# Moving one weight-remainder split per expert block from Vector to GpSimd, with earlier loads of the final gain and down biases

A Trainium2 kernel in raw Bass, reviewed for correctness before it was run.

## The reference

~~~python
import math
import jax, jax.numpy as jnp
from jax import lax
import numpy as np
D_MODEL = 1024
BATCH = 1
SEQ = 512
DEPTH = 1
HEAD_DIM = 64
DIFF_HEADS = 4
DIFF_VDIM = 2 * HEAD_DIM
DIFF_WIDTH = DIFF_HEADS * DIFF_VDIM
DIL_HEADS = 4
DIL_WIDTH = DIL_HEADS * HEAD_DIM
DIL_WINDOWS = (128, 512, 2048)
DIL_DILATIONS = (1, 4, 16)
DIL_NKEYS = DIL_WINDOWS[0] // DIL_DILATIONS[0] + 1
MEM_HEADS = 4
MEM_WIDTH = MEM_HEADS * HEAD_DIM
N_MEM = 256
D_MIX = DIFF_WIDTH + DIL_WIDTH + MEM_WIDTH
C_DIFF_Q = 0
C_DIFF_K = C_DIFF_Q + DIFF_WIDTH
C_DIFF_V = C_DIFF_K + DIFF_WIDTH
C_DIL_Q = C_DIFF_V + DIFF_WIDTH
C_DIL_K = C_DIL_Q + DIL_WIDTH
C_DIL_V = C_DIL_K + DIL_WIDTH
C_MEM_Q = C_DIL_V + DIL_WIDTH
D_IN = C_MEM_Q + MEM_WIDTH
Q_BLOCK = 128
DIL_Q_BLOCK = 64
N_EXPERTS = 32
TOP_K = 4
D_FF = D_MODEL
SWIGLU_ALPHA = 1.702
SWIGLU_LIMIT = 7.0
MOE_BLOCK = 256
NORM_EPS = 1e-5
kernel_name = "hymba_diff_dilated_mem_moe_block"
def rms_norm(x, g):
    xf = x.astype(jnp.float32)
    y = xf * lax.rsqrt(jnp.mean(xf * xf, axis=-1, keepdims=True) + NORM_EPS)
    return (y * g.astype(jnp.float32)).astype(x.dtype)
def alibi_slopes():
    n = DIFF_HEADS + DIL_HEADS
    s = 2.0 ** (-8.0 * (jnp.arange(n, dtype=jnp.float32) + 1.0) / n)
    return s[0::2], s[1::2]
def dilated_distances():
    r = jnp.array(DIL_DILATIONS, dtype=jnp.int32)
    return jnp.arange(DIL_NKEYS, dtype=jnp.int32)[None, :] * r[:, None]
def split_heads(t, n_heads, d):
    b, s, _ = t.shape
    return t.reshape(b, s, n_heads, d).transpose(0, 2, 1, 3)
def merge_heads(t):
    b, h, s, d = t.shape
    return t.transpose(0, 2, 1, 3).reshape(b, s, h * d)
def diff_attention(q1, q2, k1, k2, v, slopes, lam):
    b, h, s, dh = q1.shape
    scale = dh ** -0.5
    kpos = jnp.arange(s)
    def block(i):
        start = i * Q_BLOCK
        qb1 = lax.dynamic_slice_in_dim(q1, start, Q_BLOCK, axis=2)
        qb2 = lax.dynamic_slice_in_dim(q2, start, Q_BLOCK, axis=2)
        qpos = start + jnp.arange(Q_BLOCK)
        dist = qpos[:, None] - kpos[None, :]
        causal = dist >= 0
        bias = -slopes[:, None, None] * dist.astype(jnp.float32)
        def probs(qb, k):
            sc = jnp.einsum('bhqd,bhkd->bhqk', qb, k).astype(jnp.float32) * scale + bias
            return jax.nn.softmax(jnp.where(causal, sc, -jnp.inf), axis=-1)
        a = probs(qb1, k1) - lam * probs(qb2, k2)
        return jnp.einsum('bhqk,bhkd->bhqd', a.astype(v.dtype), v)
    o = lax.map(block, jnp.arange(s // Q_BLOCK))
    return o.transpose(1, 2, 0, 3, 4).reshape(b, h, s, v.shape[-1])
def dilated_attention(q, k, v, slopes):
    b, h, s, dh = q.shape
    scale = dh ** -0.5
    dist = dilated_distances()
    bias = -slopes[:, None, None, None] * dist.astype(jnp.float32)
    def block(i):
        start = i * DIL_Q_BLOCK
        qb = lax.dynamic_slice_in_dim(q, start, DIL_Q_BLOCK, axis=2)
        qpos = start + jnp.arange(DIL_Q_BLOCK)
        kidx = qpos[:, None, None] - dist[None]
        valid = kidx >= 0
        kidx = jnp.maximum(kidx, 0)
        kg = jnp.take(k, kidx, axis=2, mode='clip')
        vg = jnp.take(v, kidx, axis=2, mode='clip')
        sc = jnp.einsum('bhqd,bhqnkd->bhqnk', qb, kg).astype(jnp.float32) * scale + bias
        sc = jnp.where(valid, sc, -jnp.inf)
        m = jnp.max(sc, axis=-1, keepdims=True)
        p = jnp.exp(sc - m)
        denom = jnp.sum(p, axis=-1)
        o = jnp.einsum('bhqnk,bhqnkd->bhqnd', p.astype(v.dtype), vg).astype(jnp.float32) / denom[..., None]
        w = jax.nn.softmax(m[..., 0] + jnp.log(denom), axis=-1)
        return jnp.einsum('bhqn,bhqnd->bhqd', w, o)
    o = lax.map(block, jnp.arange(s // DIL_Q_BLOCK))
    return o.transpose(1, 2, 0, 3, 4).reshape(b, h, s, dh)
def memory_attention(q, mk, mv):
    scale = q.shape[-1] ** -0.5
    sc = jnp.einsum('bhsd,bhmd->bhsm', q, mk).astype(jnp.float32) * scale
    a = jax.nn.softmax(sc, axis=-1)
    return jnp.einsum('bhsm,bhmd->bhsd', a.astype(mv.dtype), mv)
def moe_ffn(h, w_router, b_router, w_gu, b_gu, w_dn, b_dn):
    b, s, d = h.shape
    t = b * s
    xf = h.reshape(t, d)
    logits = (xf @ w_router + b_router).astype(jnp.float32)
    top_v, top_e = lax.top_k(logits, TOP_K)
    gates = jax.nn.softmax(top_v, axis=-1)
    n_assign = t * TOP_K
    e_flat = top_e.reshape(-1)
    g_flat = gates.reshape(-1)
    tok_flat = jnp.arange(n_assign, dtype=jnp.int32) // TOP_K
    order = jnp.argsort(e_flat, stable=True)
    e_sorted = e_flat[order]
    counts = jnp.bincount(e_flat, length=N_EXPERTS)
    padded = (counts + MOE_BLOCK - 1) // MOE_BLOCK * MOE_BLOCK
    pad_end = jnp.cumsum(padded)
    pad_start = pad_end - padded
    start = jnp.cumsum(counts) - counts
    rank = jnp.arange(n_assign, dtype=jnp.int32) - start[e_sorted]
    dest = pad_start[e_sorted] + rank
    n_blocks = -(-n_assign // MOE_BLOCK) + N_EXPERTS
    n_rows = n_blocks * MOE_BLOCK
    row_tok = jnp.zeros((n_rows,), jnp.int32).at[dest].set(tok_flat[order])
    row_gate = jnp.zeros((n_rows,), jnp.float32).at[dest].set(g_flat[order])
    block_expert = jnp.minimum(
        jnp.searchsorted(pad_end, jnp.arange(n_blocks) * MOE_BLOCK, side='right'), N_EXPERTS - 1)
    xb = xf[row_tok].reshape(n_blocks, MOE_BLOCK, d)
    def expert_block(args):
        xe, e = args
        gu = xe @ w_gu[e] + b_gu[e]
        gate = jnp.minimum(gu[..., 0::2], SWIGLU_LIMIT)
        up = jnp.clip(gu[..., 1::2], -SWIGLU_LIMIT, SWIGLU_LIMIT)
        act = (up + 1.0) * (gate * jax.nn.sigmoid(gate * SWIGLU_ALPHA))
        return act @ w_dn[e] + b_dn[e]
    yb = lax.map(expert_block, (xb, block_expert))
    out = jnp.zeros((t, d), jnp.float32).at[row_tok].add(
        yb.reshape(n_rows, d).astype(jnp.float32) * row_gate[:, None])
    return out.reshape(b, s, d).astype(h.dtype)
def setup_inputs(seed: int = 0) -> dict:
    key = jax.random.key(seed)
    ks = jax.random.split(key, 18)
    f32 = jnp.float32
    def nrm(k, shape, scale):
        return jax.random.normal(k, shape, f32) * scale
    return {
        "x": nrm(ks[0], (BATCH, SEQ, D_MODEL), 1.0),
        "mem": nrm(ks[1], (BATCH, N_MEM, D_MODEL), 1.0),
        "attn_norm_g": 1.0 + nrm(ks[2], (DEPTH, D_MODEL), 0.02),
        "mem_norm_g": 1.0 + nrm(ks[3], (DEPTH, D_MODEL), 0.02),
        "w_in": nrm(ks[4], (DEPTH, D_MODEL, D_IN), D_MODEL ** -0.5),
        "diff_lambda_qk": nrm(ks[5], (DEPTH, 4, HEAD_DIM), 0.1),
        "diff_subln_g": 1.0 + nrm(ks[6], (DEPTH, DIFF_VDIM), 0.02),
        "w_mem_kv": nrm(ks[7], (DEPTH, D_MODEL, 2 * MEM_WIDTH), D_MODEL ** -0.5),
        "w_out": nrm(ks[8], (DEPTH, D_MIX, D_MODEL), D_MIX ** -0.5),
        "ffn_norm_g": 1.0 + nrm(ks[9], (DEPTH, D_MODEL), 0.02),
        "w_router": nrm(ks[10], (DEPTH, D_MODEL, N_EXPERTS), D_MODEL ** -0.5),
        "b_router": nrm(ks[11], (DEPTH, N_EXPERTS), 0.01),
        "w_gate_up": nrm(ks[12], (DEPTH, N_EXPERTS, D_MODEL, 2 * D_FF), D_MODEL ** -0.5),
        "b_gate_up": nrm(ks[13], (DEPTH, N_EXPERTS, 2 * D_FF), 0.01),
        "w_down": nrm(ks[14], (DEPTH, N_EXPERTS, D_FF, D_MODEL), D_FF ** -0.5),
        "b_down": nrm(ks[15], (DEPTH, N_EXPERTS, D_MODEL), 0.01),
        "final_norm_g": 1.0 + nrm(ks[16], (D_MODEL,), 0.02),
    }
def reference(x, mem, attn_norm_g, mem_norm_g, w_in, diff_lambda_qk, diff_subln_g, w_mem_kv,
              w_out, ffn_norm_g, w_router, b_router, w_gate_up, b_gate_up, w_down, b_down,
              final_norm_g):
    b, s, _ = x.shape
    diff_slopes, dil_slopes = alibi_slopes()
    for l in range(DEPTH):
        h = rms_norm(x, attn_norm_g[l])
        p = h @ w_in[l]
        lam_init = 0.8 - 0.6 * math.exp(-0.3 * l)
        lv = diff_lambda_qk[l].astype(jnp.float32)
        lam = jnp.exp(jnp.sum(lv[0] * lv[1])) - jnp.exp(jnp.sum(lv[2] * lv[3])) + lam_init
        dq = p[..., C_DIFF_Q:C_DIFF_K].reshape(b, s, DIFF_HEADS, 2, HEAD_DIM).transpose(0, 2, 3, 1, 4)
        dk = p[..., C_DIFF_K:C_DIFF_V].reshape(b, s, DIFF_HEADS, 2, HEAD_DIM).transpose(0, 2, 3, 1, 4)
        dv = split_heads(p[..., C_DIFF_V:C_DIL_Q], DIFF_HEADS, DIFF_VDIM)
        o_diff = diff_attention(dq[:, :, 0], dq[:, :, 1], dk[:, :, 0], dk[:, :, 1], dv, diff_slopes, lam)
        o_diff = rms_norm(o_diff, diff_subln_g[l]) * (1.0 - lam_init)
        o_diff = merge_heads(o_diff.astype(x.dtype))
        lq = split_heads(p[..., C_DIL_Q:C_DIL_K], DIL_HEADS, HEAD_DIM)
        lk = split_heads(p[..., C_DIL_K:C_DIL_V], DIL_HEADS, HEAD_DIM)
        lvv = split_heads(p[..., C_DIL_V:C_MEM_Q], DIL_HEADS, HEAD_DIM)
        o_dil = merge_heads(dilated_attention(lq, lk, lvv, dil_slopes).astype(x.dtype))
        mq = split_heads(p[..., C_MEM_Q:D_IN], MEM_HEADS, HEAD_DIM)
        mkv = rms_norm(mem, mem_norm_g[l]) @ w_mem_kv[l]
        mk = split_heads(mkv[..., :MEM_WIDTH], MEM_HEADS, HEAD_DIM)
        mv = split_heads(mkv[..., MEM_WIDTH:], MEM_HEADS, HEAD_DIM)
        o_mem = merge_heads(memory_attention(mq, mk, mv).astype(x.dtype))
        mix = jnp.concatenate([o_diff, o_dil, o_mem], axis=-1)
        x = x + mix @ w_out[l]
        x = x + moe_ffn(rms_norm(x, ffn_norm_g[l]), w_router[l], b_router[l],
                        w_gate_up[l], b_gate_up[l], w_down[l], b_down[l])
    return rms_norm(x, final_norm_g)
_drawn_inputs = setup_inputs
def setup_inputs(seed=0):
    import zlib
    import numpy as np
    out = dict(_drawn_inputs(seed))
    spreads = {}
    factors = {'mem_norm_g': 6.366,
     'b_gate_up': 23.871,
     'b_down': 27.567,
     'final_norm_g': 8.171,
     'diff_lambda_qk': 3.029,
     'diff_subln_g': 6.07,
     'ffn_norm_g': 3.053,
     'b_router': 4.22}
    for name, (base, spread) in spreads.items():
        noise = np.random.default_rng([zlib.crc32(name.encode()), seed]).standard_normal(out[name].shape)
        drawn = base * np.exp(spread * noise) if base else spread * noise
        out[name] = __import__('jax').numpy.asarray(drawn.astype(out[name].dtype))
    for name, factor in factors.items():
        out[name] = (out[name] * factor).astype(out[name].dtype)
    return out
~~~

## The kernel before

This version passed the check below.

Parts that the change does not touch are left out, as marked.

~~~python
import math
from contextlib import ExitStack
import numpy as np
import concourse.bass as bass
from concourse import mybir
F32 = mybir.dt.float32
F32R = mybir.dt.float32r
I32 = mybir.dt.int32
U32 = mybir.dt.uint32
ALU = mybir.AluOpType
ACT = mybir.ActivationFunctionType
AX_X = mybir.AxisListType.X
P = 128
D = 1024
KT = D // P
S = 512
NT = S // P
MEM = 256
DH = 64
HEADS = 4
DIL = ((128, 1), (512, 4), (2048, 16))
E = 32
TOPK = 4
FF = 1024
LIMIT = 7.0
ALPHA = 1.702
SIG_LIMIT = 1.0 / (1.0 + math.exp(-ALPHA * LIMIT))
EPS = 1e-5
LAM_INIT = 0.8 - 0.6 * math.exp(-0.3 * 0)
SCALE = DH ** -0.5
NEG = -1e30
UC = 512
HALF = KT // 2 * UC
PHASE_A_UNITS = 8
MAX_BLOCKS = 48
MAX_LOOPS = MAX_BLOCKS - 1
NO_ROW = 2 * TOPK * S
NARROW = 14
NARROW_ROWS = P // 2
FIRST_WHOLE = 2
LOOP_FROM = 2 * NARROW + 2
C_IDENT, C_TRI, C_ONES, C_IOTA = 0, P, 2 * P, 3 * P
C_TOK = 4 * P
C_FIRST = C_TOK + NT
C_NOT_FIRST = C_FIRST + 2 * NT
C_ORDER = C_NOT_FIRST + E
C_WIDE_AT = C_ORDER + E
C_NARROW_AT = C_WIDE_AT + MAX_BLOCKS
C_EXPERT = C_NARROW_AT + MAX_BLOCKS
N_CONST = C_EXPERT + 1
# ... lines 51 to 86 left out
def hymba_layer(nc, x, mem, attn_norm_g, mem_norm_g, w_in, diff_lambda_qk, diff_subln_g, w_mem_kv,
# ... lines 88 to 92 left out
    h_dram = nc.dram_tensor("normed_rows", (S, D), F32).ap()
    y_dram = nc.dram_tensor("expert_rows", (TOPK * S, D), F32).ap()
    bias_dram = nc.dram_tensor("split_biases", (P, FF), F32).ap()
# ... lines 96 to 104 left out
    with ExitStack() as ctx:
        def sb(name, shape, dt):
            return ctx.enter_context(nc.sbuf_tensor(name, shape, dt))
        def sem(name):
            return ctx.enter_context(nc.semaphore(name))
# ... lines 110 to 112 left out
        R = sb("turned", [P, 2 * KT * S], F32R)
        F = sb("arena", [P, 15360], F32)
# ... lines 115 to 119 left out
        gu_psum = ctx.enter_context(nc.psum_tensor("gu_bank", [P, 4 * 512], F32))
        psum = [gu_psum[:, i * 512:(i + 1) * 512] for i in range(4)]
        turn_psum = ctx.enter_context(nc.psum_tensor("turn_bank", [P, 2 * 512], F32))
        psum += [turn_psum[:, i * 512:(i + 1) * 512] for i in range(2)]
        end_psum = ctx.enter_context(nc.psum_tensor("bank", [P, 2 * 512], F32))
# ... lines 125 to 224 left out
        bias_in, bias_parts = F[:, 6144:6144 + FF], F[:, 5120:5120 + FF]
        b_dn = F[:, 12288:12288 + D]
        gates_turned = F[:, 13312:13312 + P]
        last_hot = F[:, 13568:13568 + S].rearrange("p (t s) -> p t s", t=NT)
# ... lines 229 to 233 left out
        up_t, sig_t = F[:, 7168:8192], F[:, 8192:9216]
        g_final = F[:, 11264:12288]
        back = raw[:, 0:NT, :]
        third = [raw[:, 4 + t // 2, t % 2 * D:(t % 2 + 1) * D] for t in range(NT)]
        fourth = [F[:, d0:d0 + D] for d0 in (4096, 5120, 7168, 8192)]
        scaled = back[:, 2, D:2 * D]
# ... lines 240 to 246 left out
        turned_rows = end_psum[:, :].rearrange("p (k s) -> p k s", k=KT)
        gains_turned, gains_ready = sem("gains_turned"), sem("gains_ready")
        const_in, gains_in, mem_in, x_in, pos_in, lam_in_s = (
            sem(n) for n in ("const_in", "gains_in", "mem_in", "x_in", "pos_in", "lam_in_s"))
        raw_in = [sem(f"raw_in{i}") for i in range(6)]
        hi_ready, lo_ready, half_used = sem("hi_ready"), sem("lo_ready"), sem("half_used")
        dve_seq = sem("dve_seq")
        squares, x_squares, last_square = sem("squares"), sem("x_squares"), sem("last_square")
        normed = sem("normed")
        turn_in, turn_hi, turn_lo = sem("turn_in"), sem("turn_hi"), sem("turn_lo")
        proj_in, proj_out = sem("proj_in"), sem("proj_out")
        lam_dots, lam_exp, lam_ready = sem("lam_dots"), sem("lam_exp"), sem("lam_ready")
        sc_ready, max_done, exp_done, prob_ready = (
            sem(n) for n in ("sc_ready", "max_done", "exp_done", "prob_ready"))
        pt_in, pt_out, mix_lo, pv_done, high_done, out_done, rows_normed = (
            sem(n) for n in ("pt_in", "pt_out", "mix_lo", "pv_done", "high_done", "out_done", "rows_normed"))
        x_again, wo_in, wo_done = [sem(f"x_again{i}") for i in range(2)], sem("wo_in"), sem("wo_done")
        rows_out = sem("rows_out")
        router_in, g_row_in = sem("router_in"), sem("g_row_in")
        ht_in, ht_act, ht_dve, lg_in, z_out = (sem(n) for n in ("ht_in", "ht_act", "ht_dve", "lg_in", "z_out"))
        w_rt_ready, top_ready, gates_e = sem("w_rt_ready"), sem("top_ready"), sem("gates_e")
        first_ready, first_in, exp_in, exp_ready, past_ready = (
            sem(n) for n in ("first_ready", "first_in", "exp_in", "exp_ready", "past_ready"))
        gather_go, scatter_go = sem("gather_go"), sem("scatter_go")
        chosen_ready, rank_in, hot_ready, tab_in, tab_ready = (
            sem(n) for n in ("chosen_ready", "rank_in", "hot_ready", "tab_in", "tab_ready"))
        bias_in_s, bias_ready = sem("bias_in_s"), sem("bias_ready")
        idx_ready, h_in, y_sent = (sem(n) for n in ("idx_ready", "h_in", "y_sent"))
        xtp_done, xhi_ready, xlo_ready = sem("xtp_done"), sem("xhi_ready"), sem("xlo_ready")
        atp_done, ahi_ready, alo_ready = sem("atp_done"), sem("ahi_ready"), sem("alo_ready")
        x_kept = sem("x_kept")
        ones_ready, bias_saved, bias_now_in = sem("ones_ready"), sem("bias_saved"), sem("bias_now_in")
        map_ready, map_in, map_out, part_in, part_added = (
            sem(n) for n in ("map_ready", "map_in", "map_out", "part_in", "part_added"))
        gu_done, up_ready, prod_ready, sig_ready, act_ready = (
            sem(n) for n in ("gu_done", "up_ready", "prod_ready", "sig_ready", "act_ready"))
        y_free = sem("y_free")
        gu_low_in, gu_folded, y_low_in, y_folded = (sem(n) for n in ("gu_low_in", "gu_folded", "y_low_in", "y_folded"))
        gu_half, up_half, prod_half, sig_half = (sem(n) for n in ("gu_half", "up_half", "prod_half", "sig_half"))
        gf_in, fin_sum, fin_out, tail_go = sem("gf_in"), sem("fin_sum"), sem("fin_out"), sem("tail_go")
        row_zero, last_hot_ready, norm_ready, scaled_ready, fin_act = (
            sem(n) for n in ("row_zero", "last_hot_ready", "norm_ready", "scaled_ready", "fin_act"))
        pair_back = [sem(f"pair_back{t}") for t in range(NT)]
        third_back = [sem(f"third_back{t}") for t in range(NT)]
        last_back = [sem(f"last_back{t}") for t in range(NT)]
        out_sent = sem("out_sent")
        tasks = attention_tasks()
        real = {t: i for i, t in enumerate(t for t in tasks if t and t[0] != "mix")}
        turned = {t: i for i, t in enumerate(t for t in tasks if t)}
        by_turn = list(turned)
        NR, NTURN = len(real), len(turned)
        LAG_T, LAG_V = 2, 3
        STEPS = len(tasks) + LAG_V
        def task(i):
            return tasks[i] if 0 <= i < len(tasks) else None
        def is_real(t):
            return t is not None and t[0] != "mix"
        def n_keys(t):
            return MEM if t[0] == "mem" else P * (t[2] + 1)
        N_DIFF = HEADS * NT
        def turned_part(mix, t):
# ... lines 308 to 310 left out
        TILES = [(0, MEM, True, 0, 0), (0, MEM, True, P, 0), (0, MEM, False, MEM, 0), (0, MEM, False, MEM, P)]
        for u in (1, 2, 3, 4):
            TILES += [(u, 512, False, 0, t * P) if u == 3 else (u, S, True, t * P, 0) for t in range(NT)]
        TILES += [(5, 256, False, 0, t * P) for t in range(NT)] + [(5, S, True, 256 + j * P, 0) for j in range(2)]
        N_IN = len(TILES)
        N_DENSE = 13
        TILES = [t + (all(other[0] != t[0] for other in TILES[n + 1:]),) for n, t in enumerate(TILES)]
        OUTS = [(2, 0), (0, 1), (3, 0), (1, 1), (2, 1), (3, 1)]
        OUTS = [(0, 0, 0), (1, 0, 0), (0, 0, 1), (1, 0, 1)] + [(t, k, c) for t, k in OUTS for c in range(2)]
        OUT_STEPS = (19, 20, 21, 22, 24, 26, 28, 29, 30, 31, 32, 33, 36, 37, 39, 40)
        TWO_STEPS = (22, 24, 26)
        FIRST_OUT = OUT_STEPS[0]
        X1_DONE = [OUTS.index((t, 1, 1)) + 1 for t in range(NT)]
        TWO_PARTS = (16, 17, 18)
        EARLY_FILL = (17, 18, 21) + tuple(range(22, 34)) + (36, 37)
        FILL = {i: [] for i in range(FIRST_OUT)}
# ... lines 327 to 339 left out
        DONE = {i + 1: [f[:2] for f in fills if f[2] != 0] for i, fills in FILL.items()}
        SPLIT_HI = {5: 10, 7: 11, 13: 12, 18: 13, 21: 14, 25: 15}
        HOME_FREE = {12: 10, 13: 11, 14: 12, 15: 12, 18: 14, 19: 15, 20: 14, 21: 13}
        LAST_PV = STEPS - 1
        ALL_STEPS = LAST_PV + 6
# ... lines 345 to 374 left out
        GU, DN = KT, KT // 2
# ... lines 376 to 379 left out
        def _(sp):
# ... lines 381 to 388 left out
            for half in range(1, 2 * PHASE_A_UNITS):
                if half >= 4:
                    sp.wait_ge(lo_ready, half - 3)
                first_phase(half)
                if half == 3:
# ... lines 394 to 398 left out
            def gate_up(e, k, i, free=None):
                if free is not None:
                    sp.wait_ge(lo_ready, free)
                sp.dma_start(raw[:, i % 6, :].rearrange("p (e n) -> p e n", e=1),
                             gu_dram[bass.ds(e, 1), :, k, :]
                             .rearrange("e p n -> p e n")).then_inc(raw_in[i % 6], 16)
            def down(e, j, i, free):
                sp.wait_ge(lo_ready, free)
                sp.dma_start(raw[:, i % 6, :].rearrange("p (k n) -> p k n", k=2),
                             dn_dram[bass.ds(e, 1), :, 2 * j:2 * j + 2, :]
# ... lines 409 to 422 left out
            sp.wait_ge(exp_ready, 1)
            loops = sp.value_load(loops_i[0:1, :], min_val=E - 1, max_val=MAX_LOOPS)
            with sp.Fori(1, loops + 1) as b:
                before, e = (sp.value_load(exp_i[0:1, bass.ds(b + i, 1)], min_val=0, max_val=E - 1)
                             for i in (-1, 0))
                for k in range(GU):
                    gate_up(e, k, GU + k, b * 12 + (7 + k))
                for j in range(DN):
                    down(before, j, 2 * GU + j, b * 12 + (7 + GU + j))
            e = sp.value_load(exp_i[0:1, bass.ds(loops, 1)], min_val=0, max_val=E - 1)
            for j in range(DN):
                down(e, j, GU + j, loops * 12 + (19 + j))
            early, later = sp.snap(loops * 16 + 16), sp.snap(loops * 16 + 32)
            split = [sp.snap(loops * 12 + (23 + n)) for n in range(6)]
            sp.wait_ge(y_sent, early)
            sp.sem_inc(tail_go, 1)
            for t in range(NT):
                sp.wait_ge(lo_ready, split[t])
                sp.dma_start(back[:, t, :].rearrange("p (r d) -> p r d", r=2), y_tiles[t][:, 0:2, :]).then_inc(pair_back[t], 16)
            sp.wait_ge(lo_ready, split[5])
            sp.sem_inc(tail_go, 1)
            sp.wait_ge(y_sent, later)
            for t in range(NT):
# ... lines 446 to 457 left out
        def _(pool):
            for i, g in enumerate((attn_norm_g, mem_norm_g, ffn_norm_g)):
                pool.dma_start(gain_rows[i * KT:(i + 1) * KT, :], g.rearrange("o (k p) -> (o k) p", p=P)).then_inc(gains_in, 16)
            pool.dma_start(gain_rows[3 * KT:, :], diff_subln_g).then_inc(gains_in, 16)
            pool.dma_start(lam_in, diff_lambda_qk.to_broadcast([P, 4, DH])).then_inc(lam_in_s, 16)
            pool.wait_ge(turn_lo, 2 * KT)
            for g in range(2):
# ... lines 465 to 469 left out
            pool.dma_start(bias_dram, bias_parts).then_inc(bias_saved, 16)
            pool.wait_ge(max_done, N_DIFF)
            pool.dma_start(w_rt, w_router[0].rearrange("(k p) e -> p k e", p=P)).then_inc(router_in, 16)
            pool.dma_start(b_rt, b_router.to_broadcast([P, E])).then_inc(router_in, 16)
            pool.wait_ge(max_done, real[("dil", 1, NT - 1)] + 1)
            pool.dma_start(g_row, ffn_norm_g.to_broadcast([P, D])).then_inc(g_row_in, 16)
            pool.wait_ge(normed, 6 + 2)
            pool.dma_start(h_dram[P:2 * P, :], xn[:, 1, :]).then_inc(y_sent, 16)
            pool.wait_ge(rows_out, 16 * (NT - 1))
            pool.wait_ge(y_sent, 16)
            pool.wait_ge(xtp_done, 1)
            def bias_rows_of(e):
                for c in range(4):
                    pool.dma_start(bias_now[c * E:c * E + 2, :].unsqueeze(1),
                                   bias_rows[:, e, c // 2, c % 2, :]).then_inc(bias_now_in, 16)
            pool.wait_ge(bias_saved, 16)
            pool.wait_ge(half_used, 16)
            bias_rows_of(slice(0, 1))
            pool.wait_ge(exp_ready, 1)
            loops = pool.value_load(loops_i[0:1, :], min_val=E - 1, max_val=MAX_LOOPS)
            def gather(column, n):
                n = n if isinstance(n, int) else pool.snap(n)
                pool.tensor_copy(idx_gather, tok_i[:, column]).then_inc(idx_ready, 1)
                pool.wait_ge(idx_ready, n)
                pool.sem_inc(gather_go, 1)
                pool.indirect_dma_start(h_row, None, h_dram,
                                        bass.IndirectOffsetOnAxis(idx_gather, 0),
                                        bounds_check=S - 1, oob_is_err=False).then_inc(h_in, 16)
            pool.wait_ge(tab_ready, 1)
            gather(slice(1, 2), 1)
            pool.tensor_copy(idx_scatter, y_row_i[:, bass.ds(loops, 1)]).then_inc(idx_ready, 1)
            pool.wait_ge(idx_ready, 2)
            pool.wait_ge(row_zero, 2)
            pool.indirect_dma_start(y_dram, bass.IndirectOffsetOnAxis(idx_scatter, 0), y_row, None,
                                    bounds_check=TOPK * S - 1, oob_is_err=False).then_inc(y_sent, 16)
            def scatter(b, n_idx):
                copied, rows, sent = pool.snap(n_idx), pool.snap(b + 2), pool.snap(b * 16 + 32)
                pool.wait_ge(y_sent, sent)
                pool.tensor_copy(idx_scatter, y_row_i[:, bass.ds(b, 1)]).then_inc(idx_ready, 1)
                pool.wait_ge(idx_ready, copied)
                pool.wait_ge(y_free, rows)
                pool.sem_inc(scatter_go, 1)
                pool.indirect_dma_start(y_dram, bass.IndirectOffsetOnAxis(idx_scatter, 0), y_row, None,
                                        bounds_check=TOPK * S - 1, oob_is_err=False).then_inc(y_sent, 16)
            def bias_of_block(b):
                bias_rows_of(bass.ds(pool.value_load(exp_i[0:1, bass.ds(b, 1)], min_val=0, max_val=E - 1), 1))
            pool.wait_ge(xtp_done, 2)
            gather(slice(2, 3), 3)
            pool.wait_ge(gu_done, 1)
            bias_of_block(1)
            def steps(first, end):
                with pool.Fori(first, end) as b:
                    pool.wait_ge(xtp_done, b + 1)
                    gather(bass.ds(b + 1, 1), b * 2)
                    bias_of_block(b)
                    scatter(b - 2, b * 2 + 1)
            steps(2, LOOP_FROM)
            pool.dma_start(g_final, final_norm_g.unsqueeze(0).to_broadcast([P, D])).then_inc(gf_in, 16)
            for t in range(NT):
                pool.dma_start(b_dn[t * E:(t + 1) * E, :], b_down[0]).then_inc(gf_in, 16)
            steps(LOOP_FROM, loops)
            pool.wait_ge(xtp_done, loops + 1)
            bias_of_block(loops)
            scatter(loops - 2, loops * 2)
            scatter(loops - 1, loops * 2 + 1)
            pool.wait_ge(y_sent, loops * 16 + 32)
            pool.wait_ge(h_in, loops * 16)
        @block.scalar
        def _(a):
            def hi(half, home, raw_ap, raw_sem, value, halves=1):
                a.wait_ge(raw_sem, value)
                if not isinstance(half, int):
                    a.wait_ge(half_used, half - 3)
                elif half == 3:
                    a.wait_ge(half_used, 2)
                elif half >= 4:
                    a.wait_ge(half_used, HOME_FREE.get(half, half - 3))
                a.activation(home, raw_ap, ACT.Copy).then_inc(hi_ready, halves)
            def hi_a(half):
                hi(half, split_home(half)[0], raw[:, half % 4, :], raw_in[half % 4], 16 * (half // 4 + 1),
                   1 if half < 15 else 1 + FIRST_WHOLE)
            def turned_half(t, q, src):
                a.wait_ge(ht_in, 2 * t + q + 1)
                if t >= 2:
                    a.wait_ge(lg_in, t - 1)
                a.activation(hT[:, t % 2, 4 * q:4 * q + 4, :], src.rearrange("p (k s) -> p k s", k=4),
                             ACT.Copy).then_inc(ht_act, 1)
            def square_rows(t, cols, col, ready):
                a.wait_ge(wo_done, ready)
                a.wait_ge(squares, 2 + col)
                a.activation(square_junk[:, cols], x1[t][:, cols], ACT.Square, scale=1.0 / math.sqrt(D),
                             accum_out=nrm[:, 0, col:col + 1]).then_inc(squares, 1)
            def hi_m(i, b=None):
                half, value = 16 + i, raw_value(i)
                hi(half if b is None else (b - 1) * 12 + half, w_hi[:, half % 4, :], raw[:, i % 6, :],
                   raw_in[i % 6], value if b is None else (b - 1) * 32 + value)
            def mean_square(src, col):
# ... lines 567 to 719 left out
            a.wait_ge(first_in, 1)
            a.activation(x_first, turned_rows[:, 0:FIRST_WHOLE, :], ACT.Copy).then_inc(x_kept, 1)
            a.activation(ha[:, FIRST_WHOLE:4, :], turned_rows[:, FIRST_WHOLE:4, :], ACT.Copy).then_inc(xhi_ready, 1)
            turn_x(1, 1, ha)
# ... lines 724 to 834 left out
        def _(v):
# ... lines 836 to 854 left out
            def lo(half, home, raw_ap, halves=1):
                v.wait_ge(hi_ready, half + 1)
                v.tensor_tensor(home[1], raw_ap, home[0].bitcast(F32), ALU.subtract).then_inc(lo_ready, halves)
            def lo_a(half):
                lo(half, split_home(half), raw[:, half % 4, :], 1 if half < 15 else 1 + FIRST_WHOLE)
            def lo_m(i, b=None):
                half = 16 + i
                lo(half if b is None else (b - 1) * 12 + half, (w_hi[:, half % 4, :], w_lo[:, half % 4, :]),
# ... lines 863 to 866 left out
            def split_biases():
# ... lines 868 to 871 left out
                for r0 in (E, 3 * E):
                    rows = slice(r0, r0 + E)
                    v.tensor_tensor(bias_parts[rows, :].bitcast(F32R), bias_in[rows, :], bias_parts[rows, :],
                                    ALU.subtract).then_inc(bias_ready, 1)
            v.wait_ge(mem_in, 16)
            square_sum(mr[:, 1, :], 1, square_junk, squares)
# ... lines 878 to 886 left out
            for k in range(KT):
                v.wait_ge(turn_hi, k + 1)
                v.scalar_tensor_tensor(out=mem_lo[:, k, :], in0=psum[k][:, 0:MEM], scalar=g_mem[:, k:k + 1],
                                       in1=mem_hi[:, k, :].bitcast(F32), op0=ALU.mult,
                                       op1=ALU.subtract).then_inc(turn_lo, 1)
            v.wait_ge(x_in, 16)
            square_sum(xr[:, NT - 1, :], NT - 1, square_junk, last_square)
# ... lines 894 to 899 left out
            for k in range(KT):
# ... lines 901 to 903 left out
                v.scalar_tensor_tensor(out=act_lo[:, k, :], in0=psum[4 + k % 4][:, :], scalar=g_attn[:, k:k + 1],
                                       in1=act_hi[:, k, :].bitcast(F32), op0=ALU.mult,
                                       op1=ALU.subtract).then_inc(turn_lo, 1)
            v.wait_ge(lam_in_s, 16)
            for j in range(2):
# ... lines 909 to 954 left out
            def finish(t):
                if t[0] == "mix":
# ... lines 957 to 961 left out
                    v.scalar_tensor_tensor(out=mix_low[0][part], in0=src, scalar=g_mix,
                                           in1=mix_hi[0][part].bitcast(F32), op0=ALU.mult,
                                           op1=ALU.subtract).then_inc(mix_lo, 1)
                    return
                kind, h, qb = t
                r = real[t]
                o = psum[BANK["pv", r]]
                if kind != "diff":
                    v.wait_ge(high_done, r - N_DIFF + 1)
                    v.tensor_tensor(turned_part(mix_low[1], t), o[:, 0:P], turned_part(mix_hi[1], t).bitcast(F32),
                                    ALU.subtract).then_inc(out_done, 1)
                    return
                v.wait_ge(pv_done, r + 1)
# ... lines 975 to 979 left out
            def norm_heads(t):
# ... lines 981 to 984 left out
                v.tensor_tensor(rows, rows, nrm[:, 1, qb * HEADS:(qb + 1) * HEADS].unsqueeze(2)
                                .to_broadcast([P, HEADS, P]), ALU.mult).then_inc(rows_normed, 1)
            def turned_half(t, src):
                v.wait_ge(ht_in, 2 * t + 2)
# ... lines 989 to 1013 left out
            for i in range(ALL_STEPS):
# ... lines 1015 to 1054 left out
                if i == 32:
                    v.wait_ge(router_in, 32)
                    v.tensor_tensor(w_rt, w_rt, g_ffn.unsqueeze(2).to_broadcast([P, KT, E]), ALU.mult).then_inc(w_rt_ready, 1)
            norm_rows(1)
            v.wait_ge(squares, 2 + 5)
# ... lines 1060 to 1117 left out
            def first_low(ks, n):
                v.wait_ge(xhi_ready, n)
                v.tensor_tensor(la[:, ks, :], turned_rows[:, ks, :], ha[:, ks, :].bitcast(F32),
                                ALU.subtract).then_inc(xlo_ready, 1)
            first_low(slice(FIRST_WHOLE, 4), 1)
            link(v.tensor_copy(slot_i, slot_f))
# ... lines 1124 to 1135 left out
            link(v.tensor_tensor(blk_hot[:, :, 2, :], blocks.unsqueeze(1).to_broadcast([P, pairs, MAX_BLOCKS]),
                                 blk_f.unsqueeze(2).to_broadcast([P, pairs, MAX_BLOCKS]), ALU.is_equal))
            v.tensor_tensor(blk_hot[:, :, 1, :], blk_hot[:, :, 2, :],
                            gate_e.rearrange("p t k -> p (t k)").unsqueeze(2).to_broadcast([P, pairs, MAX_BLOCKS]),
                            ALU.mult)
            v.tensor_tensor(blk_hot[:, :, 0, :], blk_hot[:, :, 2, :],
                            y_at.unsqueeze(2).to_broadcast([P, pairs, MAX_BLOCKS]), ALU.mult)
            def lane_compare(i):
                v.tensor_tensor(lane_four[i], iota.unsqueeze(1).to_broadcast([P, 4, P]),
                                loc_f[:, 4 * i:4 * i + 4].unsqueeze(2).to_broadcast([P, 4, P]),
                                ALU.is_equal).then_inc(hot_ready, 1)
            def read_table():
# ... lines 1148 to 1161 left out
            def turn_x(q, n):
                v.wait_ge(xhi_ready, n)
                v.tensor_tensor(lx[:, 4 * q:4 * q + 4, :], psum[6 + q][:, :].rearrange("p (k s) -> p k s", k=4),
                                hx[:, 4 * q:4 * q + 4, :].bitcast(F32), ALU.subtract).then_inc(xlo_ready, 1)
            def turn_act(q, n, high=ha, low=la):
                v.wait_ge(ahi_ready, n)
                v.tensor_tensor(low[:, 4 * q:4 * q + 4, :], psum[6 + q][:, :].rearrange("p (k s) -> p k s", k=4),
                                high[:, 4 * q:4 * q + 4, :].bitcast(F32), ALU.subtract).then_inc(alo_ready, 1)
            def turn_x_narrow(q, n):
                v.wait_ge(xhi_ready, n)
                high = hx[:, 4 * q:4 * q + 4, 0:NARROW_ROWS]
                v.tensor_tensor(hx[:, 4 * q:4 * q + 4, NARROW_ROWS:P], turned_rows[:, 4 * q:4 * q + 4, 0:NARROW_ROWS],
                                high.bitcast(F32), ALU.subtract).then_inc(xlo_ready, 1)
            def turn_act_narrow(q, n):
                v.wait_ge(ahi_ready, n)
                high = ha[:, 4 * q:4 * q + 4, 0:NARROW_ROWS]
                v.tensor_tensor(ha[:, 4 * q:4 * q + 4, NARROW_ROWS:P], turned_rows[:, 4 * q:4 * q + 4, 0:NARROW_ROWS],
                                high.bitcast(F32), ALU.subtract).then_inc(alo_ready, 1)
            def clamp(n, folded=None):
                if folded is None:
# ... lines 1182 to 1193 left out
                    v.wait_ge(atp_done, turns)
                v.scalar_tensor_tensor(out=act[0:rows, :], in0=sig_t[0:rows, :], scalar=SIG_LIMIT, in1=up_t[0:rows, :],
                                       op0=ALU.min, op1=ALU.mult).then_inc(act_ready, 1)
            number_blocks()
            for i in (1, 2, 3):
                lane_compare(i)
            v.wait_ge(xtp_done, 1)
            lane_compare(0)
            first_low(slice(4, KT), 2)
            lo_m(2)
            lo_m(3)
            read_table()
            for i in range(4, GU + 1):
                lo_m(i)
            turn_x_narrow(0, 3)
            turn_x_narrow(1, 4)
            for q, (ready, up_s, prod_s) in enumerate(((gu_half, up_half, prod_half), (gu_done, up_ready, prod_ready))):
                v.wait_ge(ready, 1)
                pairs = gu_psum[:, q * D:(q + 1) * D].rearrange("p (i two) -> p two i", two=2)
                part = up_t[:, q * 512:(q + 1) * 512]
                v.tensor_scalar(part, pairs[:, 1, :], 1.0 + LIMIT, 1.0 - LIMIT, ALU.min, ALU.max).then_inc(up_s, 1)
                v.wait_ge(up_s, 1)
                v.scalar_tensor_tensor(out=part, in0=pairs[:, 0, :], scalar=LIMIT, in1=part, op0=ALU.min,
                                       op1=ALU.mult).then_inc(prod_s, 1)
            lo_m(GU + 1)
            lo_m(GU + 2)
            v.wait_ge(sig_half, 1)
            activate(1, None)
            lo_m(GU + 3)
            loops = v.value_load(loops_i[0:1, :], min_val=E - 1, max_val=MAX_LOOPS)
            def wide_after_wide(b):
                for i in range(4, 7):
                    lo_m(GU + i, b)
                turn_act(0, b * 2)
                turn_act(1, b * 2 + 1)
                for i in range(7, 11):
                    lo_m(GU + i, b)
                clamp(b + 1)
                lo_m(GU + 11, b)
                turn_x(0, b * 2 + 3)
                turn_x(1, b * 2 + 4)
                activate(b + 1, b)
                for i in range(12, 16):
                    lo_m(GU + i, b)
            def wide_after_narrow(b, narrow_next):
                for i in range(4, 7):
                    lo_m(GU + i, b)
                turn_act_narrow(0, b * 2)
                turn_act_narrow(1, b * 2 + 1)
                for i in range(7, 11):
                    lo_m(GU + i, b)
                clamp(b + 1)
                lo_m(GU + 11, b)
                for q in range(2):
                    if narrow_next:
                        turn_x_narrow(q, b * 2 + (3 + q))
                    else:
                        turn_x(q, b * 2 + (3 + q))
                activate(b + 1, b)
                for i in range(12, 16):
                    lo_m(GU + i, b)
            def narrow_after_wide(b, folded):
                for i in range(4, 7):
                    lo_m(GU + i, b)
                turn_act(0, b * 2)
                turn_act(1, b * 2 + 1)
                for i in range(7, 12):
                    lo_m(GU + i, b)
                turn_x(0, b * 2 + 3)
                turn_x(1, b * 2 + 4)
                clamp(b + 1, folded)
                lo_m(GU + 12, b)
                activate(b + 1, b, NARROW_ROWS)
                for i in range(13, 16):
                    lo_m(GU + i, b)
            narrow_after_wide(1, 1)
            with v.Fori(1, NARROW) as n:
                wide_after_narrow(n * 2, True)
                narrow_after_wide(n * 2 + 1, n + 1)
            wide_after_narrow(LOOP_FROM - 2, False)
            wide_after_wide(LOOP_FROM - 1)
            with v.Fori(LOOP_FROM, loops) as b:
                wide_after_wide(b)
            b = loops
            for i in range(4, 7):
                lo_m(GU + i, b)
            turn_act(0, b * 2)
            turn_act(1, b * 2 + 1)
            for i in range(7, 11):
                lo_m(GU + i, b)
            clamp(b + 1)
            lo_m(GU + 11, b)
            activate(b + 1, b)
            lo_m(GU + 12, b)
            lo_m(GU + 13, b)
            turn_act(0, b * 2 + 2, hx, lx)
            turn_act(1, b * 2 + 3, hx, lx)
            link(v.tensor_tensor(picked, picked, gate_e.unsqueeze(3).to_broadcast([P, NT, TOPK, E]), ALU.mult))
            v.tensor_reduce(gate_map, picked.rearrange("p t k e -> p t e k"), AX_X, ALU.add).then_inc(map_ready, 1)
            lo_m(GU + 14, b)
            lo_m(GU + 15, b)
            link(v.tensor_copy(last_tok, tok_i[:, bass.ds(b, 1)]))
            for t in range(NT):
# ... lines 1297 to 1300 left out
            for t, r in order:
# ... lines 1302 to 1312 left out
                v.tensor_tensor(x1[t], x1[t], rows, ALU.add).then_inc(fin_sum, 1)
            v.wait_ge(gf_in, 80)
            v.wait_ge(fin_sum, 3 * NT + 1 + 3)
            v.tensor_tensor(scaled, x1[2], g_final, ALU.mult).then_inc(scaled_ready, 1)
            v.wait_ge(squares, 7 + NT)
            rsqrt(NT, 0, norm_ready)
            for t in (0, 1, 3):
                v.scalar_tensor_tensor(out=x1[t], in0=x1[t], scalar=nrm[:, 1, t:t + 1], in1=g_final,
                                       op0=ALU.mult, op1=ALU.mult).then_inc(fin_out, 1)
        @block.tensor
        def _(pe):
            def three(bank, a, b, first=False, last=False):
                pe.matmul(bank, a[0], b[0], start=first, stop=False)
                pe.matmul(bank, a[0], b[1], start=False, stop=False)
                return pe.matmul(bank, a[1], b[0], start=False, stop=last)
            def two(bank, a, b, first=False, last=False):
                pe.matmul(bank, a, b[0], start=first, stop=False)
                return pe.matmul(bank, a, b[1], start=False, stop=last)
            def w_part(slot, c0, c1):
                return w_hi[:, slot, c0:c1], w_lo[:, slot, c0:c1]
            def project(n, part=None):
                u, width, turned_out, c0, s0, is_last = TILES[n]
                bank = psum[proj_bank(n)][:, 0:width]
                rows_hi, rows_lo = (mem_hi, mem_lo) if u == 0 else (act_hi, act_lo)
                for k in range(KT) if part is None else range(part * (KT // 2), (part + 1) * (KT // 2)):
                    half = 2 * u + k // 4
                    at0 = k % 4 * UC + c0
                    if k % 4 == 0:
                        pe.wait_ge(lo_ready, half + 1)
                    if turned_out:
                        ins = three(bank, w_part(half % 4, at0, at0 + P),
# ... lines 1344 to 1351 left out
            def project_out(j, part):
# ... lines 1353 to 1356 left out
                else:
                    pe.wait_ge(mix_lo, t + 1)
                pe.wait_ge(lo_ready, half + 1)
                w = split_home(half)
                for kk in range(4) if part is None else range(2 * part, 2 * part + 2):
# ... lines 1362 to 1527 left out
            pe.matmul(ranks[3], ones, chosen_sum[:, 1, :], start=True, stop=False)
            pe.matmul(ranks[3], tri, chosen[:, 3, :], start=False, stop=True).then_inc(rank_in, 1)
            pe.matmul(count_psum, ones, chosen_sum[:, 1, :], start=False, stop=True).then_inc(rank_in, 1)
            pe.wait_ge(first_ready, 1)
            for q in range(2):
# ... lines 1533 to 1538 left out
                if q == 0:
                    pe.wait_ge(past_ready, 2)
                    pe.matmul(both_exp_psum, ones[0:E, :], at_blocks, start=True, stop=True).then_inc(exp_in, 1)
            def fill_table():
                for n in range(NT * TOPK):
# ... lines 1544 to 1549 left out
            def half_in(i, b):
                half = 16 + i
                pe.wait_ge(lo_ready, half + 1 if b is None else (b - 1) * 12 + (half + 1))
                return half % 4
            def gate_up(k, i, b, rows=(hx, lx), between=None, narrow=False):
# ... lines 1555 to 1607 left out
            def down(j, i, b, rows=(ha, la), bank=4, narrow=False):
# ... lines 1609 to 1618 left out
                ins.then_inc(half_used, 1)
            pe.wait_ge(x_kept, 1)
            for k in range(FIRST_WHOLE):
                gate_up_first(k)
# ... lines 1623 to 1703 left out
            for j in range(DN):
# ... lines 1705 to 1709 left out
                down(j, GU + j, b + 1, (hx, lx), 0)
            pe.wait_ge(gf_in, 80)
            pe.wait_ge(map_out, 1)
            pe.wait_ge(last_hot_ready, NT)
# ... lines 1714 to 1742 left out
_INS = ["x", "mem", "attn_norm_g", "mem_norm_g", "w_in", "diff_lambda_qk", "diff_subln_g", "w_mem_kv", "w_out",
        "ffn_norm_g", "w_router", "b_router", "w_gate_up", "b_gate_up", "w_down", "b_down", "final_norm_g"]
def kernel(**inputs):
# ... lines 1746 to 1752 left out
    for name, a in given.items():
        arrays[f"in_{name}_dram"] = a
        args.append(nc.dram_tensor(f"in_{name}_dram", a.shape, mybir.dt.from_np(a.dtype), kind="ExternalInput").ap())
    args.append(nc.dram_tensor("out_0_dram", (1, S, D), F32, kind="ExternalOutput").ap())
# ... lines 1757 to 1760 left out
~~~

## The change

Vector computes the low part of every weight half, so it limits the alternating narrow and wide blocks. For trips b = 1 to 28 the change gives the low part of the last down-projection half to GpSimd. GpSimd signals `lo_last_down`, and Vector forwards that into `lo_ready` in its usual order, so the weight loader and TensorE keep their counts. The loads of `g_final` and `b_dn` move to just after the first gather, and the GpSimd loop is split where the offloading ends.

~~~diff
--- before.py
+++ after.py
@@ -273,9 +273,9 @@
         bias_in_s, bias_ready = sem("bias_in_s"), sem("bias_ready")
         idx_ready, h_in, y_sent = (sem(n) for n in ("idx_ready", "h_in", "y_sent"))
         xtp_done, xhi_ready, xlo_ready = sem("xtp_done"), sem("xhi_ready"), sem("xlo_ready")
         atp_done, ahi_ready, alo_ready = sem("atp_done"), sem("ahi_ready"), sem("alo_ready")
-        x_kept = sem("x_kept")
+        x_kept, lo_last_down = sem("x_kept"), sem("lo_last_down")
         ones_ready, bias_saved, bias_now_in = sem("ones_ready"), sem("bias_saved"), sem("bias_now_in")
         map_ready, map_in, map_out, part_in, part_added = (
             sem(n) for n in ("map_ready", "map_in", "map_out", "part_in", "part_added"))
         gu_done, up_ready, prod_ready, sig_ready, act_ready = (
@@ -496,8 +496,11 @@
                                         bass.IndirectOffsetOnAxis(idx_gather, 0),
                                         bounds_check=S - 1, oob_is_err=False).then_inc(h_in, 16)
             pool.wait_ge(tab_ready, 1)
             gather(slice(1, 2), 1)
+            pool.dma_start(g_final, final_norm_g.unsqueeze(0).to_broadcast([P, D])).then_inc(gf_in, 16)
+            for t in range(NT):
+                pool.dma_start(b_dn[t * E:(t + 1) * E, :], b_down[0]).then_inc(gf_in, 16)
             pool.tensor_copy(idx_scatter, y_row_i[:, bass.ds(loops, 1)]).then_inc(idx_ready, 1)
             pool.wait_ge(idx_ready, 2)
             pool.wait_ge(row_zero, 2)
             pool.indirect_dma_start(y_dram, bass.IndirectOffsetOnAxis(idx_scatter, 0), y_row, None,
@@ -512,23 +515,28 @@
                 pool.indirect_dma_start(y_dram, bass.IndirectOffsetOnAxis(idx_scatter, 0), y_row, None,
                                         bounds_check=TOPK * S - 1, oob_is_err=False).then_inc(y_sent, 16)
             def bias_of_block(b):
                 bias_rows_of(bass.ds(pool.value_load(exp_i[0:1, bass.ds(b, 1)], min_val=0, max_val=E - 1), 1))
+            def low_of_last_down(b):
+                half = 16 + GU + 11
+                pool.wait_ge(hi_ready, (b - 1) * 12 + (half + 1))
+                pool.tensor_tensor(w_lo[:, half % 4, :], raw[:, (GU + 11) % 6, :], w_hi[:, half % 4, :].bitcast(F32),
+                                   ALU.subtract).then_inc(lo_last_down, 1)
             pool.wait_ge(xtp_done, 2)
             gather(slice(2, 3), 3)
             pool.wait_ge(gu_done, 1)
             bias_of_block(1)
-            def steps(first, end):
+            low_of_last_down(1)
+            def steps(first, end, low):
                 with pool.Fori(first, end) as b:
+                    if low:
+                        low_of_last_down(b)
                     pool.wait_ge(xtp_done, b + 1)
                     gather(bass.ds(b + 1, 1), b * 2)
                     bias_of_block(b)
                     scatter(b - 2, b * 2 + 1)
-            steps(2, LOOP_FROM)
-            pool.dma_start(g_final, final_norm_g.unsqueeze(0).to_broadcast([P, D])).then_inc(gf_in, 16)
-            for t in range(NT):
-                pool.dma_start(b_dn[t * E:(t + 1) * E, :], b_down[0]).then_inc(gf_in, 16)
-            steps(LOOP_FROM, loops)
+            steps(2, LOOP_FROM - 1, True)
+            steps(LOOP_FROM - 1, loops, False)
             pool.wait_ge(xtp_done, loops + 1)
             bias_of_block(loops)
             scatter(loops - 2, loops * 2)
             scatter(loops - 1, loops * 2 + 1)
@@ -1220,8 +1228,11 @@
             v.wait_ge(sig_half, 1)
             activate(1, None)
             lo_m(GU + 3)
             loops = v.value_load(loops_i[0:1, :], min_val=E - 1, max_val=MAX_LOOPS)
+            def pass_last_down(b):
+                v.wait_ge(lo_last_down, b)
+                v.sem_inc(lo_ready, 1)
             def wide_after_wide(b):
                 for i in range(4, 7):
                     lo_m(GU + i, b)
                 turn_act(0, b * 2)
@@ -1242,26 +1253,27 @@
                 turn_act_narrow(1, b * 2 + 1)
                 for i in range(7, 11):
                     lo_m(GU + i, b)
                 clamp(b + 1)
-                lo_m(GU + 11, b)
                 for q in range(2):
                     if narrow_next:
                         turn_x_narrow(q, b * 2 + (3 + q))
                     else:
                         turn_x(q, b * 2 + (3 + q))
+                pass_last_down(b)
                 activate(b + 1, b)
                 for i in range(12, 16):
                     lo_m(GU + i, b)
             def narrow_after_wide(b, folded):
                 for i in range(4, 7):
                     lo_m(GU + i, b)
                 turn_act(0, b * 2)
                 turn_act(1, b * 2 + 1)
-                for i in range(7, 12):
+                for i in range(7, 11):
                     lo_m(GU + i, b)
                 turn_x(0, b * 2 + 3)
                 turn_x(1, b * 2 + 4)
+                pass_last_down(b)
                 clamp(b + 1, folded)
                 lo_m(GU + 12, b)
                 activate(b + 1, b, NARROW_ROWS)
                 for i in range(13, 16):
~~~

## The check

The check is the build for the chip, then a run in the instruction-level simulator with its race detector on. The run must end, and the outputs must be finite and agree with the reference within bounds. The ways it can end:

A. it passes
B. a data race: two accesses to the same memory (SBUF, PSUM or DRAM) that nothing orders, a PSUM bank conflict among them
C. a semaphore race: a wait that different increments can meet, or an increment or clear that is not ordered with a wait and can change what the wait sees
D. deadlock or hang: instructions wait on each other for ever, whether the build finds the cycle, the simulator stops, or the run times out
E. NaN or inf turns up in an output or on the way
F. wrong values: finite, but they differ from the reference by more than the check allows
G. a read of memory that was never written or still holds another tile's data, or an access out of bounds
H. the build refuses the kernel: no space, an operand or instruction that the hardware rules do not allow, or a check of the builder such as low-precision accumulation
I. the chip stops the program with an error

## The review, before the run

**Trip counts.** `LOOP_FROM` is 30. `pass_last_down` runs for b = 1, then 2 to 27 in the `Fori`, then 28. GpSimd runs `low_of_last_down(1)`, then `steps(2, 29, True)` for 2 to 28. Both sides make 28 trips. Trip 29 keeps `lo_m(GU + 11, b)`. `steps(29, loops, False)` is valid because loops is at least 31.

**Indices.** `half` = 35, so the slot is 3. The raw slot is 19 % 6 = 1. Both hold for every b, since 12 divides by 4 and by 6. The wait `(b - 1) * 12 + 36` matches the old `lo_m`.

**Data ordering.** `hi` waits for `half_used` before it overwrites `w_hi`, so GpSimd's `hi_ready` wait also covers the old `w_lo` slot. The next load of raw slot 1 needs `lo_ready` 12b + 24. That is the count the forwarded increment reaches. RAW on `w_lo` runs through `lo_last_down`, then `lo_ready`, to TensorE. These are sound.

**GpSimd program order (least trusted).** Step b now runs `low_of_last_down(b)`, `wait_ge(xtp_done, b + 1)`, `gather` of block b+1, `bias_of_block(b)`, then `scatter(b - 2)`. The new first wait needs the high part of half 35 + 12(b-1). ScalarE makes it only after `a.wait_ge(half_used, half - 3)`, which is 32 + 12(b-1).

That count means TensorE has finished half i = 15. The loader shows that half is gate-up k = 7 of `exp_i[b]`, block b itself.

`bias_of_block(b)` fetches the gate-up bias for that same block, but now stands behind this wait. If TensorE adds the bias before it retires k = 7, there is a cycle:
- TensorE waits for block b's bias.
- GpSimd waits for `hi_ready`.
- ScalarE waits for `half_used` from TensorE.

With b = 2, GpSimd needs `hi_ready` 48, which needs `half_used` 44, which is k = 7 of block 2. The bias for block 2 is issued only afterwards. Block 1 escapes because its `bias_of_block(1)` precedes `low_of_last_down(1)`. The loop reverses that order.

The TensorE bias code is not shown. Only a bias matmul placed after the one that signals `half_used` for k = 7 would avoid this cycle. Formerly `bias_of_block(b)` needed only `xtp_done` b+1, reached in iteration b-1.

The gather of block b+1 is also held back. Its rows feed `turn_x(..., b * 2 + 3)` in iteration b. That is safe only if ScalarE splits half 19 before its x copies.

**Position of `pass_last_down`.** It follows `turn_x`, whereas `lo_m(GU + 11)` came first. It therefore requires TensorE to transpose the next x rows before the last down half. This looks plausible but is not visible.

**Semaphore forwarding.** The Trainium skill's PSUM page says a sequencer-only increment may fire before earlier engine instructions complete. In `narrow_after_wide`, no wait on Vector's own work separates `lo_m(GU + 10)` from `v.sem_inc(lo_ready, 1)`. The increment could meet a wait meant for half 34 unless `xhi_ready` orders it. In `wide_after_narrow` `clamp` lies between, and probably has such a wait.

**Early loads.** `g_final` and `b_dn` cover F columns 11264 to 13312. They used to load after the narrow blocks. Table building should be over at `tab_ready`, but a hidden buffer for narrow folding there would race. `gf_in` still totals 80.

**Legality and numerics.** GpSimd touches only SBUF here. The subtraction and the operand types are unchanged, so no new numerical error is expected. A two-input GpSimd operation is slower and shares SBUF ports with Vector, which is only a cost.

Chances: A 22%, B 8%, C 8%, D 56%, E 1%, F 1%, G 1%, H 2%, I 1%.

Forecast: D

## The result

The version failed with a semaphore race.

~~~text
SemaphoreRace: DVE (I-2903) increments semaphore 115:lo_ready from 35 to 36 and is not ordered after SP (I-6679)'s wait for it >= 33, which can be met by DVE (I-2893) (incremented it to 33) and also by this update: on hardware the wait may pass after either.
~~~

## The repair

A later version passed the same check. Against the failing version:

~~~diff
--- before.py
+++ after.py
@@ -519,29 +519,28 @@
             def low_of_last_down(b):
                 half = 16 + GU + 11
                 pool.wait_ge(hi_ready, (b - 1) * 12 + (half + 1))
                 pool.tensor_tensor(w_lo[:, half % 4, :], raw[:, (GU + 11) % 6, :], w_hi[:, half % 4, :].bitcast(F32),
                                    ALU.subtract).then_inc(lo_last_down, 1)
             pool.wait_ge(xtp_done, 2)
             gather(slice(2, 3), 3)
             pool.wait_ge(gu_done, 1)
             bias_of_block(1)
-            low_of_last_down(1)
             def steps(first, end, low):
                 with pool.Fori(first, end) as b:
                     if low:
-                        low_of_last_down(b)
+                        low_of_last_down(b - 1)
                     pool.wait_ge(xtp_done, b + 1)
                     gather(bass.ds(b + 1, 1), b * 2)
                     bias_of_block(b)
                     scatter(b - 2, b * 2 + 1)
-            steps(2, LOOP_FROM - 1, True)
-            steps(LOOP_FROM - 1, loops, False)
+            steps(2, LOOP_FROM, True)
+            steps(LOOP_FROM, loops, False)
             pool.wait_ge(xtp_done, loops + 1)
             bias_of_block(loops)
             scatter(loops - 2, loops * 2)
             scatter(loops - 1, loops * 2 + 1)
             pool.wait_ge(y_sent, loops * 16 + 32)
             pool.wait_ge(h_in, loops * 16)
         @block.scalar
         def _(a):
             def hi(half, home, raw_ap, raw_sem, value, halves=1):
@@ -1225,19 +1224,19 @@
                                        op1=ALU.mult).then_inc(prod_s, 1)
             lo_m(GU + 1)
             lo_m(GU + 2)
             v.wait_ge(sig_half, 1)
             activate(1, None)
             lo_m(GU + 3)
             loops = v.value_load(loops_i[0:1, :], min_val=E - 1, max_val=MAX_LOOPS)
             def pass_last_down(b):
                 v.wait_ge(lo_last_down, b)
-                v.sem_inc(lo_ready, 1)
+                v.tensor_copy(nrm[:, 3, 15:16], cst[:, 0:1]).then_inc(lo_ready, 1)
             def wide_after_wide(b):
                 for i in range(4, 7):
                     lo_m(GU + i, b)
                 turn_act(0, b * 2)
                 turn_act(1, b * 2 + 1)
                 for i in range(7, 11):
                     lo_m(GU + i, b)
                 clamp(b + 1)
                 lo_m(GU + 11, b)
~~~

## Which parts matter

Each of these was run through the same check:

- only the part of the repair at lines 528 to 528 (from `low_of_last_down(1)`) of the failing version: deadlocked ("DeadlockException: Deadlock detected! / simulate(): machine quiescent with 31 timeline(s) still parked — deadlock: /   core 0 I-1238: parked on SemWait { wait: SyncWait { sync_type: semaphore, id: 191, ant_name: Some("prod_ready"), wait_mode: sem_ge_imm, wait_value: Some(2), wait_reg: None }, receive_overhead_ns: 8 }")
- only the part of the repair at lines 532 to 532 (from `low_of_last_down(b)`) of the failing version: failed with a data race ("RaceCondition: Single-core race (core 0) / WRITE(w_lo) without proper synchronization with prior op WRITE(w_lo) which is Pool instruction #39, but this WRITE is only synchronized with Pool instructions through #32. / Prior Instruction I-456 :  PL TensorTensor wait:S[hi_ready]>=36 out=[dt.float32r@w_lo_set+6144:[[8192, 128], [1, 2048]]] in=[dt.float32@raw_set+2048:[[12288, 128], [1, 2048]], dt.float32@w_hi_set+6144:[[8192, 128], [1, 2048]]] op=AluOpType.subtract  update:S[lo_last_down]++1")
- only the part of the repair at lines 1234 to 1234 (from `v.sem_inc(lo_ready, 1)`) of the failing version: deadlocked ("DeadlockException: Deadlock detected! / simulate(): machine quiescent with 16 timeline(s) still parked — deadlock: /   core 0 I-1415: parked on SemWait { wait: SyncWait { sync_type: semaphore, id: 189, ant_name: Some("gu_done"), wait_mode: sem_ge_reg, wait_value: None, wait_reg: Some("Activation_tmp_1321") }, receive_overhead_ns: 8 }")
- the repair without its part at lines 528 to 528 (from `low_of_last_down(1)`) of the failing version: failed with a data race ("RaceCondition: Single-core race (core 0) / WRITE(w_lo) without proper synchronization with prior op WRITE(w_lo) which is Pool instruction #39, but this WRITE is only synchronized with Pool instructions through #32. / Prior Instruction I-456 :  PL TensorTensor wait:S[hi_ready]>=36 out=[dt.float32r@w_lo_set+6144:[[8192, 128], [1, 2048]]] in=[dt.float32@raw_set+2048:[[12288, 128], [1, 2048]], dt.float32@w_hi_set+6144:[[8192, 128], [1, 2048]]] op=AluOpType.subtract  update:S[lo_last_down]++1")
- the repair without its part at lines 532 to 532 (from `low_of_last_down(b)`) of the failing version: deadlocked ("DeadlockException: Deadlock detected! / simulate(): machine quiescent with 35 timeline(s) still parked — deadlock: /   core 0 I-1238: parked on SemWait { wait: SyncWait { sync_type: semaphore, id: 191, ant_name: Some("prod_ready"), wait_mode: sem_ge_imm, wait_value: Some(2), wait_reg: None }, receive_overhead_ns: 8 }")
- the repair without its part at lines 537 to 538 (from `steps(2, LOOP_FROM - 1, True)`) of the failing version: deadlocked ("DeadlockException: Deadlock detected! / simulate(): machine quiescent with 24 timeline(s) still parked — deadlock: /   core 0 I-1510: parked on SemWait { wait: SyncWait { sync_type: semaphore, id: 116, ant_name: Some("half_used"), wait_mode: sem_ge_imm, wait_value: Some(360), wait_reg: None }, receive_overhead_ns: 8 }")

## Why

**The increment in the message.** `lo_ready` stands at half + 1. `lo_m(GU + 8)` handles half 16 + 16 = 32 and brings the count to 33. `lo_m(GU + 9)` brings 34 and `lo_m(GU + 10)` brings 35. Half 35, the one handed to GpSimd, brings 36 on trip b = 1. The update "from 35 to 36" is therefore `v.sem_inc(lo_ready, 1)` in `pass_last_down(1)`, called from `narrow_after_wide(1, 1)`.

**The wait in the message.** SP waits in `gate_up(e, k, GU + k, b * 12 + (7 + k))`. For b = 2 and k = 2 that is 24 + 9 = 33. It then reloads `raw` slot (8 + 2) % 6 = 4. `lo_m(GU + 8)` reads that same slot, since 16 % 6 = 4.

**Why both updates can meet it.** The other `lo_ready` increments around it are attached to Vector's `tensor_tensor` instructions and land when those complete. `sem_inc` is a sequencer operation, so by itself it does not wait for the completion of earlier Vector work.

What stands before it is `v.wait_ge(lo_last_down, b)`. GpSimd meets that after `hi_ready` 36, which ScalarE gives after `half_used` 32. That means half 31 has been used, and TensorE used it after `lo_ready` 32.

So the chain secures the count up to 32 and no further. The increments to 33, 34 and 35 may still be outstanding. If the sequencer's increment comes next, it makes the 33 itself. The two `turn_x` waits on `xhi_ready` lie between, and the report shows they did not supply the missing order.

**The line that removes it.** `v.tensor_copy(nrm[:, 3, 15:16], cst[:, 0:1]).then_inc(lo_ready, 1)` puts the update on an engine instruction. It queues behind the earlier `lo_m` work and increments on completion. This is a cure, because the count again says that every earlier half is done. The copied value appears to be a dummy. With this line alone, the run reports no semaphore race and deadlocks instead.

**The second fault.** In the failing version's GpSimd loop, `low_of_last_down(b)` comes first, and `gather` and `bias_of_block(b)` come after it. For b = 2, GpSimd waits for `hi_ready` 48 with block 2's bias still unissued. ScalarE needs `half_used` 44 to give 48, which is gate-up k = 7 of block 2.

The run with only line 1234 repaired parks on `gu_done`. That fits TensorE being unable to finish the block without its bias. The TensorE bias code is left out, so the exact cycle is not settled.

The repair moves the split of trip b behind step b's gather, bias and scatter. Its three parts belong together:
- Without line 528's part, `low_of_last_down(1)` runs twice, and a later write of `w_lo`, most likely the second run's, is reported as unordered with I-456.
- Without line 532's part, trip 1's split never runs, and Vector has no `lo_last_down` of 1 to pass on. The run deadlocks on `prod_ready` 2.
- Without lines 537 to 538, only 27 splits run. Half 27 × 12 + 35 = 359 is never passed on, and the run parks on `half_used` 360.

Added to line 1234's part, these three parts cure the deadlock. They do not touch the increment the message names. The early loads of `g_final` and `b_dn` are unchanged by the repair and play no part.

**Not settled.** The repaired GpSimd order with `sem_inc` kept was not run. The run with only line 532's part still holds `sem_inc` and reports the same data race as the repair without line 528's part, since trip 1's split runs twice there too; why that report came out rather than the semaphore race is not shown.

## On a chip

By the Trainium skill's page "PSUM — Partial Sum Buffer", semaphore operations belong to the sequencer, which waits only for earlier instructions to be dispatched, so the early increment can happen on a chip. SP could then reload `raw` slot 4 while `lo_m(GU + 8)` still has to read it, or TensorE could use half 32 before its `w_lo` is written, giving wrong values. No run on a chip is shown.

## The review in hindsight

The review named the cause but chose another letter. Under "Semaphore forwarding" it says that in `narrow_after_wide` "no wait on Vector's own work separates `lo_m(GU + 10)` from `v.sem_inc(lo_ready, 1)`", yet it gave C 8%.

The check under "Data ordering" went only as far as the count 12b + 24, "the count the forwarded increment reaches". That count holds even if the forwarded increment comes early, because Vector's three attached increments below it must also have landed. The counts just below it, 33 to 35 on trip 1, were not checked there.

It also left the doubt at "a wait meant for half 34 unless `xhi_ready` orders it" without numbers. Following `lo_last_down` back through `hi_ready` 36 and `half_used` 32 shows that this chain secures `lo_ready` 32 and no more. The first exposed wait is then 33, for half 32, on trip 1.

By its own arithmetic the predicted cycle begins at b = 2, after this increment. The forecast fault appears to be real all the same: with only the `sem_inc` line repaired, the kernel deadlocks. The TensorE bias code and the order of the x transposes were left out, so the weight on D was reasonable. The ranking of two faults by which trip comes first was missing.

## What to carry to other kernels

When a semaphore that counts completed engine work also gets a bare sequencer increment, work out which count is already guaranteed at that point. Check each wait above that count, up to the value the bare increment is meant to give: it may be met by the wrong update. The remedy used here attaches the increment to an engine instruction behind the counted work in the same queue; check that it completes after that work. When two faults are suspected, find the trip on which each first acts: curing the first may only uncover the second, as here.
